# A change to a kernel

A Trainium2 kernel in Tile. Each change is traced through the code before it is run; then its result is given, and at the end why.

## The inputs

From the reference program:

~~~python
D_MODEL = 2048
BATCH = 1
SEQ = 256
DEPTH = 1
GRID_W = 64
D_MIX = D_MODEL
NH_A = 4
DH_A = D_MIX // 2 // NH_A
W_A = NH_A * DH_A
NH_B = 8
DH_B = (D_MIX - W_A) // NH_B
W_B = NH_B * DH_B
CHUNK = 64
WIN_ROWS_MAX = 8
WIN_COLS = 16
D_FF = ((8 * D_MODEL // 3 + 255) // 256) * 256
CONV_W = 3
N_MOD = 6
N_GATES = 4 * NH_A
IN_SIZES = (W_A, W_A, W_A, W_A, N_GATES, W_B, W_B, W_B)
IN_COLS = sum(IN_SIZES)
IN_SPLITS = tuple(int(s) for s in np.cumsum(IN_SIZES)[:-1])
EPS = 1e-6
DEPTH_2 = 2
N_MIXERS = 2
N_A = (DEPTH_2 + N_MIXERS - 1) // N_MIXERS
N_B = DEPTH_2 // N_MIXERS
NORM_EPS = 1e-6
SGU_BLOCK = 128
SGU_WIDTH = 2 * D_MODEL
SGU_GROUPS = 16
SGU_GROUP_DIM = SGU_WIDTH // SGU_GROUPS
MLA_HEADS = 16
Q_LORA_RANK = 448
KV_LORA_RANK = 512
QK_NOPE_DIM = 128
QK_ROPE_DIM = 64
V_HEAD_DIM = 128
MLA_WIDTH = MLA_HEADS * V_HEAD_DIM
ROPE_THETA = 10000.0
Q_BLOCK = 128
_drawn_inputs = setup_inputs
def setup_inputs(seed=0):
    out = dict(first_inputs(seed))
    for name, value in second_inputs(seed + 1).items():
        if name != "x":
            out[name + "_2"] = value
    return out
def setup_inputs(seed=0):
    import zlib
    import numpy as np
    out = dict(_drawn_inputs(seed))
    spreads = {}
    factors = {'g_norm1': 8.0,
     'g_head_a': 8.0,
     'rpb': 8.0,
     'g_norm2': 8.0,
     'conv_b': 8.0,
     'ada_b_2': 3.246,
     'post_g_2': 2.752,
     'sgu_norm_g_2': 6.012,
     'sgu_b_s_2': 5.077,
     'mla_q_norm_g_2': 8.0,
     'mla_kv_norm_g_2': 3.817}
    for name, (base, spread) in spreads.items():
        noise = np.random.default_rng([zlib.crc32(name.encode()), seed]).standard_normal(out[name].shape)
        drawn = base * np.exp(spread * noise) if base else spread * noise
        out[name] = __import__('jax').numpy.asarray(drawn.astype(out[name].dtype))
    for name, factor in factors.items():
        out[name] = (out[name] * factor).astype(out[name].dtype)
    return out
~~~

## The kernel

This version passes the check below. Parts that the changes do not touch are left out, as marked.

~~~python
from contextlib import ExitStack
import numpy as np
import concourse.bass as bass
import concourse.tile as tile
from concourse import mybir
from concourse._compat import with_exitstack
F32 = mybir.dt.float32
F32R = mybir.dt.float32r
AF = mybir.ActivationFunctionType
ALU = mybir.AluOpType
AX = mybir.AxisListType
PSUM = bass.MemoryType.PSUM
P = 128
S = 256
NB = 2
D = 2048
KD = D // P
DFF = 5632
KF = DFF // P
NCOL = 1024
KSUB = 2
UNITS = ((0, 1), (1, 1)) + tuple((k, 2) for k in range(2, 16, 2))
CHUNKS = ((0, 1), (1, 1), (2, 2), (4, 2), (6, 4), (10, 6))
LOOK = 2
DIRECT = 10
PIN = True
FILL = 0.0
DELAY = 1
ZB = 4
ZFROM = 0
ZSTEPS = 1
EPS = 1e-6
EXP_SET = "natural_log_exp_and_others"
C_ID, C_UP, C_LO, C_WIN, C_COS, C_SIN, C_REV, C_ALL = 0, 128, 256, 384, 448, 512, 576, 704
class Pinned:
    def __init__(self, tc, engine, state):
        self.tc, self.engine, self.state = tc, engine, state
    def __getattr__(self, name):
        f = getattr(self.engine, name)
        def call(*args, **kw):
            traced = self.tc.nc.cur_bb.bb.instructions
            n = len(traced)
            r = f(*args, **kw)
            if self.state["on"]:
                last = self.state["last"]
                for i in traced[n:]:
                    key = str(i.engine)
                    if key in last:
                        self.tc.add_manual_dep(i, last[key], ORDER, reason="order")
                    last[key] = i.name
            return r
        return call
ORDER = mybir.DependencyInfo(mybir.DependencyClass.NoSync, mybir.DependencyReason.DATA)
def constants():
    c = np.zeros((P, C_ALL), np.float32)
    r = np.arange(P)
    c[:, C_ID:C_ID + P] = np.eye(P)
    c[:, C_UP:C_UP + P] = r[:, None] <= r[None, :]
    c[:, C_LO:C_LO + P] = r[:, None] >= r[None, :]
    col = np.arange(64)
    first = np.clip(col - 8, 0, 48)[::-1]
    inside = (col[None, :] >= first[:, None]) & (col[None, :] < first[:, None] + 16)
    c[:, C_REV:C_REV + P] = np.kron(np.eye(2), np.eye(64)[::-1])
    c[:, C_WIN:C_WIN + 64] = np.tile(np.where(inside, 0.0, 1e30), (2, 1))
    inv = np.float32(10000.0) ** (-np.arange(0, 64, 2, dtype=np.float32) / np.float32(64))
    ang = (np.arange(S, dtype=np.float32)[:, None] * inv[None, :]).astype(np.float32)
    for b in range(NB):
        c[:, C_COS + 32 * b:C_COS + 32 * b + 32] = np.cos(ang[b * P:(b + 1) * P])
        c[:, C_SIN + 32 * b:C_SIN + 32 * b + 32] = np.sin(ang[b * P:(b + 1) * P])
    return c
@with_exitstack
def net(ctx: ExitStack, tc: tile.TileContext, I, out: bass.AP, until=None):
    nc = tc.nc
    pin = {"on": False, "last": {}}
    V, A, T, SY = (Pinned(tc, e, pin) for e in (nc.vector, nc.scalar, nc.tensor, nc.sync))
    G = nc.gpsimd
    def pinned(on):
        pin["on"] = on
        pin["last"].clear()
    def pool(name, bufs=1, stack=ctx, **kw):
        return stack.enter_context(tc.tile_pool(name=name, bufs=bufs, **kw))
    keep = pool("keep")
    wp = pool("wp")
    sm = pool("sm")
    ps = pool("ps", space=PSUM)
    def mm_bank():
        return ps.tile([P, 512], F32, tag="mm", name="mm", bufs=4)
    def at_bank():
        return ps.tile([P, 512], F32, tag="at", name="at", bufs=2)
    def ms_bank():
        return ps.tile([P, 512], F32, tag="ms", name="ms", bufs=2)
    def small(n, tag, bufs=4):
        return sm.tile([P, n], F32, tag=tag, name=tag, bufs=bufs)
    st_pool = [None]
    def stage8():
        return st_pool[0].tile([P, NB, NCOL], F32, tag="b8", name="b8", bufs=1)
    def stage4():
        return st_pool[0].tile([P, NB, 512], F32, tag="b4", name="b4", bufs=2)
    def scratch_hT():
        return keep.tile([P, 4, D], F32, tag="hT", name="scr")
    def w512(tag="w512", bufs=4):
        return sm.tile([P, 512], F32, tag=tag, name=tag, bufs=bufs)
    s1 = ctx.enter_context(ExitStack())
    s1m = pool("s1m", stack=s1)
    f8 = st_pool[0] = pool("f8", stack=s1)
    def slot(tag, shape, name, dt=F32):
        return f8.tile(shape, dt, tag=tag, name=name, bufs=1)
    A.preload_act_table_set(EXP_SET)
    cst = keep.tile([P, C_ALL], F32, name="cst")
    vecT = keep.tile([P, 352 + 32], F32, name="vecT")
    x = keep.tile([P, NB, D], F32, name="x")
    ones = keep.tile([P, P], F32, name="ones")
    mhalf = keep.tile([P, 8], F32, name="mhalf")
    adaT = keep.tile([P, 12, KD], F32, name="adaT")
    biasT = keep.tile([P, 12, KD], F32, name="biasT")
    cond = keep.tile([P, 2 * KD], F32, name="cond")
    mods = keep.tile([P, 5, KD], F32, name="mods")
    ident = cst[:, C_ID:C_ID + P]
    flip = cst[:, C_REV:C_REV + P]
    ones_r = keep.tile([P, P], F32R, name="ones_r")
    V.memset(ones, 1.0)
    V.tensor_copy(ones_r, ones)
    V.memset(mhalf, -0.5)
    rows = slot("f0", [P, 16, P], "rows")
    brows = rows[0:96, 4:6]
    G.memset(rows[:, 0:4], 0.0)
    SY.dma_start(out=rows[0:16, 3, :], in_=I["c"].rearrange("o (k p) -> (o k) p", p=P))
    SY.dma_start(out=rows[16:32, 3, :], in_=I["c_2"].rearrange("o (k p) -> (o k) p", p=P))
    SY.dma_start(out=cst, in_=I["cst"])
    def fm(name, row0, blk, n, width=P, src=None):
        src = I[name] if src is None else src
        SY.dma_start(out=rows[row0:row0 + n, blk, 0:width], in_=src)
    flat = lambda n, p=P: I[n].rearrange("o (k p) -> (o k) p", p=p)
    def load_first():
        SY.dma_start(out=brows[:, 0, :], in_=flat("b_ada"))
        fm("g_norm1", 0, 0, 16, src=flat("g_norm1"))
        fm("g_norm2", 16, 0, 16, src=flat("g_norm2"))
        fm("pre_g_2", 32, 0, 32, src=flat("pre_g_2"))
        fm("g_head_a", 64, 0, 8, src=flat("g_head_a"))
    def load_second():
        SY.dma_start(out=brows[:, 1, :], in_=flat("ada_b_2"))
        cw = I["conv_w"][0].rearrange("j (k p) -> (j k) p", p=P)
        fm("cw", 0, 1, 128, src=cw[0:128])
        fm("cw", 0, 2, 4, src=cw[128:132])
        fm("cb", 4, 2, 44, src=flat("conv_b"))
    def load_third():
        fm("pg", 48, 2, 32, src=flat("post_g_2"))
        fm("ng", 80, 2, 16, src=I["sgu_b_s_2"][0])
        fm("kv", 96, 2, 4, src=flat("mla_kv_norm_g_2"))
        fm("qn", 100, 2, 4, width=112, src=flat("mla_q_norm_g_2", 112))
    def transpose_first():
        pt = ms_bank()
        T.transpose(pt[:, 0:96], brows[:, 0, :], ident[0:96, 0:96])
        T.transpose(pt[:, 96:168], rows[0:72, 0, :], ident[0:72, 0:72])
        V.tensor_copy(biasT[:, 0:6, :].rearrange("p s k -> p (s k)"), pt[:, 0:96])
        V.tensor_copy(vecT[:, 0:72], pt[:, 96:168])
    def transpose_rest():
        pt = ms_bank()
        T.transpose(pt[:, 0:96], brows[:, 1, :], ident[0:96, 0:96])
        T.transpose(pt[:, 96:224], rows[:, 1, :], ident)
        T.transpose(pt[:, 224:328], rows[0:104, 2, :], ident[0:104, 0:104])
        V.tensor_copy(biasT[:, 6:12, :].rearrange("p s k -> p (s k)"), pt[:, 0:96])
        V.tensor_copy(vecT[:, 112:344], pt[:, 96:328])
    def vec(r0, n, blk=0):
        base = (0, 112, 240)[blk] + r0
        return vecT[:, base:base + n]
    pc = ms_bank()
    T.transpose(pc[:, 0:32], rows[0:32, 3, :], ident[0:32, 0:32])
    cT = small(32, "s32")
    V.tensor_copy(cT, pc[:, 0:32])
    e32 = small(32, "s32")
    A.activation(e32, cT, AF.Exp, scale=-1.0)
    V.tensor_scalar(out=e32, in0=e32, scalar1=1.0, scalar2=None, op0=ALU.add)
    V.reciprocal(e32, e32)
    V.tensor_mul(cond, cT, e32)
    def raw_tile():
        return wp.tile([P, KSUB * NCOL], F32, tag="raw", name="raw", bufs=4)
    ada_sets = [("w_ada", 0, j, 0) for j in range(6)] + [("ada_w_2", l, j, 16) for l in range(2) for j in range(3)]
    def ada_products(sets, c0, width, new_raw):
        wn, l, j, k0 = ada_sets[sets[0]]
        ns = len(sets)
        acc = wp.tile([P, NCOL], F32, tag="acc", name="acc", bufs=2)[:, 0:ns * width]
        kpp = KSUB * NCOL // (ns * width)
        src = I[wn][l, :, j * D:(j + ns) * D].rearrange("(k p) (s n) -> p k s n", p=P, s=ns)[:, :, :, c0:c0 + width]
        for kp in range(KD // kpp):
            raw = new_raw()
            for s in range(ns):
                SY.dma_start(out=raw.rearrange("p (k s n) -> p k s n", k=kpp, s=ns)[:, :, s],
                             in_=src[:, kp * kpp:(kp + 1) * kpp, s])
            for k in range(kpp):
                kb = kp * kpp + k
                cs = cond[:, k0 + kb:k0 + kb + 1]
                rk = raw[:, k * ns * width:(k + 1) * ns * width]
                if kb == 0:
                    V.tensor_scalar(out=acc, in0=rk, scalar1=cs, scalar2=None, op0=ALU.mult)
                else:
                    V.scalar_tensor_tensor(out=acc, in0=rk, scalar=cs, in1=acc, op0=ALU.mult, op1=ALU.add)
                if kb < KD - 1:
                    yield "load" if k == kpp - 1 else "product"
        return acc
    def ada_fold(acc):
        pf = ms_bank()
        nb = acc.shape[1] // P
        for b in range(nb):
            T.matmul(pf[:, b:b + 1], lhsT=acc[:, b * P:(b + 1) * P], rhs=ones[:, 0:1], start=True, stop=True)
        return pf[:, 0:nb]
    def ada_store(pf, sets, c0):
        ns, s0 = len(sets), sets[0]
        nb = pf.shape[1] // ns
        cs = slice(c0 // P, c0 // P + nb)
        V.tensor_tensor(out=adaT[:, s0:s0 + ns, cs], in0=pf.rearrange("p (s n) -> p s n", s=ns),
                        in1=biasT[:, s0:s0 + ns, cs], op=ALU.add)
    def ada_unit(si, c0):
        steps = ada_products([si], c0, NCOL, raw_tile)
        while True:
            try:
                if next(steps) == "load":
                    yield
            except StopIteration as done:
                ada_store(ada_fold(done.value), [si], c0)
                yield
                return
    def ada_gen():
        for si in range(2, len(ada_sets)):
            for half in range(2):
                yield from ada_unit(si, half * NCOL)
    ada = ada_gen()
    ada_state = {"done": 0, "credit": 0.0}
    def ada_step():
        try:
            next(ada)
            ada_state["done"] += 1
        except StopIteration:
            pass
    def ada_until(nsets):
        while ada_state["done"] < (nsets - 2) * 16:
            ada_step()
    def stage(total, rate, first=5.0, last=7.0):
        ada_state.update(rate=rate, at=0.0, first=first, last=total - last, credit=0.0)
    def tick(amount):
        ada_state["at"] += amount
        if ada_state["first"] <= ada_state["at"] <= ada_state["last"]:
            ada_state["credit"] += amount * ada_state["rate"]
            while ada_state["credit"] >= 1.0:
                ada_state["credit"] -= 1.0
                ada_step()
    def per_load(nn):
        return 4 if nn <= 512 else 2
    def load_piece(W, ks, i, m, n0, nn):
        r0, pr = ks[i]
        raw = raw_tile()[0:pr, 0:m * nn]
        SY.dma_start(out=raw.rearrange("p (k n) -> p k n", k=m),
                     in_=W[r0:r0 + m * pr, n0:n0 + nn].rearrange("(k p) n -> p k n", p=pr))
        return raw
    def split(src):
        pr, n = src.shape
        hi = wp.tile([P, NCOL], F32R, tag="hi", name="hi", bufs=3)[0:pr, 0:n]
        lo = wp.tile([P, NCOL], F32R, tag="lo", name="lo", bufs=3)[0:pr, 0:n]
        A.copy(hi, src)
        V.tensor_tensor(out=lo, in0=src, in1=hi.bitcast(F32), op=ALU.subtract)
        return hi, lo
    def products(hi, lo, kb0, acts, nn, nb, banks, first, last):
        pr = hi.shape[0]
        for b in range(NB):
            bs = slice(b * P, (b + 1) * P)
            for k, (xh, xl) in enumerate(acts):
                for w, a, st, sp in ((hi, xh, kb0 + k == first, False), (lo, xh, False, False),
                                     (hi, xl, False, kb0 + k == last)):
                    for c in range(nn // nb):
                        T.matmul(banks[b][c][:, 0:nb], lhsT=a[0:pr, bs], rhs=w[:, k * nn + c * nb:k * nn + (c + 1) * nb],
                                 start=st, stop=sp)
    def products_direct(w, kb0, acts, nn, nb, banks, first, last):
        pr = w.shape[0]
        for b in range(NB):
            for k, a in enumerate(acts):
                for c in range(nn // nb):
                    T.matmul(banks[b][c][:, 0:nb], lhsT=a[0:pr, b * P:(b + 1) * P],
                             rhs=w[:, k * nn + c * nb:k * nn + (c + 1) * nb], start=kb0 + k == first, stop=kb0 + k == last)
    def piece(W, ks, i, m, n0, nn, nb, banks, lhs, gi, first, last):
        raw = load_piece(W, ks, i, m, n0, nn)
        u = max(1, per_load(nn) // KSUB)
        for k0 in range(0, m, u):
            ku = min(u, m - k0)
            hi, lo = split(raw[:, k0 * nn:(k0 + ku) * nn])
            acts = [lhs(i + k0 + k, gi) for k in range(ku)]
            products(hi, lo, i + k0, acts, nn, nb, banks, first, last)
        tick(m * nn / (KSUB * NCOL))
    def new_banks(nn, nb):
        return [[mm_bank() for _ in range(nn // nb)] for _ in range(NB)]
    def side_banks():
        return [[at_bank()] for _ in range(NB)]
    def stream_steps(W, ks, groups, lhs, evac):
        for gi, (n0, nn, nb) in enumerate(groups):
            banks = new_banks(nn, nb)
            per = per_load(nn)
            for i in range(0, len(ks), per):
                piece(W, ks, i, min(per, len(ks) - i), n0, nn, nb, banks, lhs, gi, 0, len(ks) - 1)
                if i + per < len(ks):
                    yield
            evac(gi, n0, banks)
            yield
    def stream(*args):
        for _ in stream_steps(*args):
            pass
    def kblocks(rows_, p=P):
        return [(i * p, p) for i in range(rows_ // p)]
    def cgroups(c0, n, width=512, nb=512):
        return [(c0 + i * width, width, nb) for i in range(n // width)]
    def split_lhs(spool, srcT, order=None, pair=None):
        have = {}
        def get(i, gi):
            if i % 2 == 0:
                kb = order[i] if order else i
                if pair is None:
                    h = spool.tile([P, 2, S], F32R, tag="sh", name="sh", bufs=3)
                    l = spool.tile([P, 2, S], F32R, tag="sl", name="sl", bufs=3)
# ... lines 317 to 325 left out
    def row_bc(cols, dst):
        n = cols.shape[1]
        ch = sm.tile([P, 2, n], F32R, tag="ch", name="ch", bufs=2)
        V.tensor_copy(ch[:, 0], cols)
        V.tensor_tensor(out=ch[:, 1], in0=cols, in1=ch[:, 0].bitcast(F32), op=ALU.subtract)
        for c in range(0, n, 4):
            pt = ms_bank()
            for part in range(2):
                dg = sm.tile([P, 512], F32R, tag="w512", name="dg", bufs=4)
# ... lines 335 to 339 left out
    def row_load(src, n0, n, dst):
        SY.dma_start(out=dst, in_=bass.AP(tensor=src.tensor, offset=n0, ap=[[0, P], [1, n]]))
    def rsqrt_mean(dst, sums, n, width):
        V.tensor_scalar(out=dst, in0=sums, scalar1=1.0 / n, scalar2=EPS, op0=ALU.mult, op1=ALU.add)
        G.tensor_tensor(out=dst, in0=dst, in1=mhalf[:, 0:width], op=ALU.pow)
    def ssq_acc(src, acc):
        j = w512("junk", 1)
        A.activation(j[:, 0:src.shape[-1]], src, AF.Square, accum_out=acc)
    def fold(parts):
        s = small(2, "s2")
        V.tensor_reduce(out=s, in_=parts, axis=AX.X, op=ALU.add)
        return s
    def to_hT(r, a, b, hh, hl, chunks=tuple((4 * c, 4) for c in range(4))):
        for k0, kn in chunks:
            xs = sm.tile([P, NB, 512], F32, tag="xs", name="xs", bufs=2)
# ... lines 355 to 372 left out
    def new_hT():
        h = keep.tile([P, 2, KD, S], F32R, tag="hT", name="hT")
        return h[:, 0], h[:, 1]
    def scale_plus_one(dst, sc, g):
        V.scalar_tensor_tensor(out=dst, in0=sc, scalar=1.0, in1=g, op0=ALU.add, op1=ALU.mult)
    def evac_tm(banks, dst, nb=512, scale=None):
        for t in range(NB):
            for c, bk in enumerate(banks[t]):
                d = dst[:, t, c * nb:(c + 1) * nb]
                if scale is not None:
                    A.mul(d, bk[:, 0:nb], scale)
                elif c % 2:
                    V.tensor_copy(d, bk[:, 0:nb])
                else:
                    A.copy(d, bk[:, 0:nb])
    def transpose_pair(src, col, width=P, perm=None):
        pt = ms_bank()
        for k in range(2):
            for t in range(NB):
                T.transpose(pt[0:width, k * S + t * P:][:, :P], src[:, t, col + k * width:][:, :width], perm or ident)
        return pt
    def finish(t):
        with ExitStack():
            for b in range(NB):
                SY.dma_start(out=out[0, b * P:(b + 1) * P, :], in_=t[:, b, :])
    raws = [0]
    def head_raw():
        raws[0] += 1
        return slot(f"h{raws[0] % 3}", [P, KSUB * NCOL], "hraw")
# ... lines 402 to 404 left out
    def load_x():
        for t in range(NB):
            SY.dma_start(out=x[:, t, :], in_=I["x"][0, t * P:(t + 1) * P, :])
        load_first()
        transpose_first()
        parts = small(8, "ssq")
        for t in range(NB):
            for c in range(4):
                ssq_acc(x[:, t, c * 512:(c + 1) * 512], parts[:, t * 4 + c:t * 4 + c + 1])
        rsqrt_mean(r1, fold(parts.rearrange("p (t c) -> p t c", t=NB)), D, 2)
    def unit_cost(ui):
        return 16 * (0.1 + UNITS[ui][1] * 0.27)
    accs = {}
    def unit_products(ui):
        k0, kn = UNITS[ui]
        accs[ui] = yield from ada_products([0, 1], k0 * P, kn * P, head_raw)
    def unit_scaled(ui):
        k0, kn = UNITS[ui]
        xs = sm.tile([P, NB, 256], F32, tag="xs", name="xs", bufs=2)
        for t in range(NB):
            V.tensor_scalar(out=xs[:, t, 0:kn * P], in0=x[:, t, k0 * P:(k0 + kn) * P], scalar1=r1[:, t:t + 1],
                            scalar2=None, op0=ALU.mult)
        return xs
    def unit_folds(ui, xs):
        k0, kn = UNITS[ui]
        pf = ada_fold(accs.pop(ui))
        pt = ms_bank()
        for k in range(kn):
            for t in range(NB):
                T.transpose(pt[:, k * S + t * P:][:, :P], xs[:, t, k * P:(k + 1) * P], ident)
        return pf, pt
    def unit_modulates(ui, pf, pt):
        k0, kn = UNITS[ui]
        qs = slice(k0, k0 + kn)
        ada_store(pf, [0, 1], k0 * P)
        scale_plus_one(mods[:, 0, qs], adaT[:, 1, qs], vec(0, 16)[:, qs])
        h3 = hf[:, k0 % 8:k0 % 8 + kn, :] if k0 < DIRECT else w512().rearrange("p (k s) -> p k s", k=2)[:, 0:kn]
        for k in range(kn):
            A.activation(h3[:, k, :], pt[:, k * S:(k + 1) * S], AF.Identity,
                         scale=mods[:, 0, k0 + k:k0 + k + 1], bias=adaT[:, 0, k0 + k:k0 + k + 1])
        A.copy(hh[:, qs, :], h3)
        return h3
    def unit_ends(ui, h3):
        k0, kn = UNITS[ui]
        V.tensor_tensor(out=hl[:, k0:k0 + kn, :], in0=h3, in1=hh[:, k0:k0 + kn, :].bitcast(F32), op=ALU.subtract)
    W = I["w_in"][0]
    env = {}
    SLOTS = {"vb": "f0", "va": "f0", "qaT": "f1", "kaT": "h0", "catA": "h0", "catB": "h1", "kbT": "h2", "hA": "h2",
             "qbT": "h3"}
    def fm_tile(name):
        if name not in env:
            env[name] = slot(SLOTS[name], [P, 8, S], name)
        return env[name]
    def tm_tile(name):
        return slot(SLOTS[name], [P, NB, NCOL], name)
    def lhs_h(i, gi):
        return hh[:, i, :], hl[:, i, :]
    def to_fm(st, name, first, n, scale=None, perm=None):
        dstT = fm_tile(name)
        for k in range(0, n, 2):
            pt = transpose_pair(st, k * P, perm=perm)
            dst = dstT[:, first + k:first + k + 2, :].rearrange("p k s -> p (k s)")
            if scale is not None:
                A.mul(dst, pt, scale)
            else:
                (A.copy if k % 4 else V.tensor_copy)(dst, pt)
    def evac_fm(name, first=0):
        def go(gi, n0, banks):
            st = stage4()
            evac_tm(banks, st)
            to_fm(st, name, first + 4 * gi, 4)
        return go
    QS_B = -P ** -0.5
    pinned(PIN)
    first = unit_products(0)
    next(first)
    load_x()
    for _ in first:
        pass
    unit_ends(0, unit_modulates(0, *unit_folds(0, unit_scaled(0))))
    load_second()
    load_third()
    kb_s = [stage4(), stage4()]
    qk_s = slot("f1", [P, 2, NB, 512], "qk")
    qb_s, ka_s = qk_s[:, 0], qk_s[:, 1]
    vb_s = []
    def vb_tile():
        if not vb_s:
            vb_s.append(tm_tile("vb"))
        return vb_s[0]
    def kb_done():
        for c in range(2):
            to_fm(kb_s[c], "kbT", 4 * c, 4)
    sets = {"A": [(5136, NCOL, lambda c: kb_s[c], kb_done),
                  (4624, 512, lambda c: qb_s, lambda: to_fm(qb_s, "qbT", 4, 4, QS_B, flip))],
            "B": [(6160, NCOL, lambda c: vb_tile()[:, :, c * 512:(c + 1) * 512], lambda: None),
                  (1024, 512, lambda c: ka_s, lambda: to_fm(ka_s, "kaT", 0, 4))]}
    slots = []
    for ci, (k0, kn) in enumerate(CHUNKS):
        for turn, s_ in enumerate("BA" if ci % 2 else "AB"):
            opens = turn == 1 or ci == 0
            closes = turn == 0 or ci == len(CHUNKS) - 1
            for g, (n0, nn, dst, done) in enumerate(sets[s_]):
                per, u = per_load(nn), per_load(nn) // KSUB
                for i in range(k0, k0 + kn, per):
                    m = min(per, k0 + kn - i)
                    for kk in range(0, m, u):
                        ku = min(u, m - kk)
                        slots.append(dict(g=(s_, g), n0=n0, nn=nn, dst=dst, done=done, i=i, m=m, kk=kk, ku=ku,
                                          first=k0 if opens else -1, last=k0 + kn - 1 if closes else -1,
                                          opens=opens and i + kk == k0, closes=closes and i + kk + ku == k0 + kn,
                                          final=ci == len(CHUNKS) - 1, cost=ku * nn / NCOL))
    raw_of, hl_of, banks_of, parked = {}, {}, {}, set()
    def convert(j):
        if j < len(slots):
            s = slots[j]
            if s["kk"] == 0:
                raw_of[s["g"]] = load_piece(W, kblocks(D), s["i"], s["m"], s["n0"], s["nn"])
            src = raw_of[s["g"]][:, s["kk"] * s["nn"]:(s["kk"] + s["ku"]) * s["nn"]]
            hl_of[j] = src if s["i"] < DIRECT else split(src)
    def park(s):
        for t in range(NB):
            for c, bk in enumerate(banks_of[s["g"]][t]):
                d = s["dst"](c)[:, t, :]
                if s["g"] in parked:
                    V.tensor_tensor(out=d, in0=d, in1=bk, op=ALU.add)
                else:
                    A.copy(d, bk)
        parked.add(s["g"])
        if s["final"]:
            s["done"]()
    due = [min(j for j, s in enumerate(slots) if s["i"] + s["kk"] + s["ku"] > k0) - 3 for k0, _ in UNITS]
    started, current, tails, scaled, spent = 1, None, [], {}, 0.0
    for j in range(LOOK):
        convert(j)
    for j, s in enumerate(slots):
        def finish_tails():
            for tail in tails:
                ui, stage_, v = tail
                if stage_ == 1:
                    tail[1:] = [2, unit_modulates(ui, *v)]
                elif stage_ == 2:
                    unit_ends(ui, v)
                    tail[1:] = [3, None]
                    if ui == 1:
                        transpose_rest()
        pace = 0.0
        for u in range(1, len(UNITS)):
            todo = sum(unit_cost(q) for q in range(1, u + 1)) - spent
            room = sum(q["cost"] for q in slots[j:max(due[u], j) + 1])
            pace = max(pace, todo / room)
        direct = s["i"] < DIRECT
        busy_ = (0.0 if direct else 1.2 * s["cost"]) + (2.5 * s["cost"] if j and slots[j - 1]["closes"] else 0) + 0.6 * len(tails)
        budget = max(pace * s["cost"], FILL * (s["cost"] * (5.8 if direct else 4.4) - busy_)) - 0.05
        ended = []
        todo_ = [lambda: convert(j + LOOK), finish_tails]
        while budget > 0 and (started < len(UNITS) or current):
            if current is None:
                current = (started, unit_products(started))
                scaled[started] = unit_scaled(started)
                started += 1
            ui, steps = current
            if next(steps, "end") == "end":
                ended.append(ui)
                current = None
            if todo_:
                todo_.pop(0)()
            budget -= unit_cost(ui) / 16
            spent += unit_cost(ui) / 16
        for f in todo_:
            f()
        tails = [t for t in tails if t[1] < 3]
        if s["opens"]:
            banks_of[s["g"]] = side_banks() if s["g"][1] else new_banks(s["nn"], 512)
        kb = s["i"] + s["kk"]
        ends = (s["nn"], 512, banks_of[s["g"]], s["first"], s["last"])
        w = hl_of.pop(j)
        if s["i"] < DIRECT:
            products_direct(w, kb, [hf[:, (kb + k) % 8, :] for k in range(s["ku"])], *ends)
        else:
            products(*w, kb, [lhs_h(kb + k, 0) for k in range(s["ku"])], *ends)
        for ui in ended:
            tails.append([ui, -DELAY, None])
        for tail in tails:
            if tail[1] == 0:
                tail[1:] = [1, unit_folds(tail[0], scaled.pop(tail[0]))]
            elif tail[1] < 0:
                tail[1] += 1
        if s["closes"]:
            if s["final"] and s["g"][0] == "B":
                pinned(False)
            park(s)
    vb = vb_tile()
    stage(48, 1.07, 1.0, 2.0)
    rpb = I["rpb"]
    kbT, qbT, catB = env["kbT"], env["qbT"], fm_tile("catB")
    def neighbours(h):
        bt = s1m.tile([P, 6, 64], F32, tag="w256", name="bt", bufs=3)
        for half in range(2):
            SY.dma_start(out=bt[half * 64:half * 64 + 64],
                         in_=bass.AP(tensor=rpb.tensor, offset=(h * 15 + 5 - half) * 31 - 48,
                                     ap=[[1, 64], [31, 6], [1, 64]]))
        V.tensor_tensor(out=bt, in0=cst[:, C_WIN:C_WIN + 64].unsqueeze(1).to_broadcast([P, 6, 64]), in1=bt,
                        op=ALU.subtract)
        sc = at_bank()
        for b in range(NB):
            T.matmul(sc[:, b * S:(b + 1) * S], lhsT=qbT[:, h, b * P:(b + 1) * P], rhs=kbT[:, h, :], start=True, stop=True)
        sb = w512()
        mx = small(2, "mx")
        sr = small(2, "sr")
        for b in range(NB):
            bs = slice(b * S, (b + 1) * S)
            V.tensor_tensor_reduce(out=sb[:, bs], in0=sc[:, bs],
                                   in1=bt[:, 2 - 2 * b:6 - 2 * b, :].rearrange("p a c -> p (a c)"),
                                   scale=1.0, scalar=3e38, op0=ALU.add, op1=ALU.min, accum_out=mx[:, b:b + 1])
            A.activation(sb[:, bs], sb[:, bs], AF.Exp, scale=-1.0, bias=mx[:, b:b + 1], accum_out=sr[:, b:b + 1])
        V.reciprocal(sr, sr)
        pp = at_bank()
        for b in range(NB):
            bs = slice(b * S, (b + 1) * S)
            V.tensor_scalar(out=sb[:, bs], in0=sb[:, bs], scalar1=sr[:, b:b + 1], scalar2=None, op0=ALU.mult)
            for s in range(NB):
                T.transpose(pp[:, s * S + b * P:][:, :P], sb[:, b * S + s * P:][:, :P], flip)
        pT = w512()
        A.copy(pT, pp)
        po = at_bank()
        for s in range(NB):
            T.matmul(po[:, 0:S], lhsT=vb[:, s, h * P:(h + 1) * P], rhs=pT[:, s * S:(s + 1) * S],
                     start=s == 0, stop=s == 1)
        V.tensor_copy(catB[:, h, :], po[:, 0:S])
    for h in range(4, 8):
        neighbours(h)
    bg = keep.tile([P, 16], F32, name="bg")
    gt = keep.tile([P, NB, 4, 4], F32, name="gt")
    SY.dma_start(out=bg, in_=bass.AP(tensor=I["b_gates"].tensor, offset=0, ap=[[0, P], [1, 16]]))
    def evac_gates(gi, n0, banks):
        if gi == 0:
            for t in range(NB):
                V.tensor_tensor(out=gt[:, t].rearrange("p a b -> p (a b)"), in0=banks[t][0][:, 0:16], in1=bg, op=ALU.add)
            env["qb0"] = stage4()
        st = env["qb0"]
        for t in range(NB):
            if gi == 0:
                A.copy(st[:, t, 0:248], banks[t][0][:, 16:264])
            else:
                V.tensor_copy(st[:, t, 248:512], banks[t][0][:, 0:264])
        if gi == 1:
            to_fm(st, "qbT", 0, 4, QS_B, flip)
    stream(W, kblocks(D), cgroups(4096, 528, 264, 264), lhs_h, evac_gates)
    def gate_prep():
        f = gt[:, :, 1::2, :]
        li = gt[:, :, 0::2, :]
        sh = lambda t: t.rearrange("p (t d h) -> p t d h", t=NB, d=2)
        lf = keep.tile([P, 16], F32, name="lf")
        bc = keep.tile([P, 16], F32, name="bc")
        gs = keep.tile([P, 16], F32, name="gs")
        em = keep.tile([P, 16], F32, name="em")
        a = small(16, "s16")
        V.scalar_tensor_tensor(out=sh(a), in0=f, scalar=-1.0, in1=f, op0=ALU.mult, op1=ALU.max)
        A.activation(a, a, AF.Exp, scale=-1.0)
        A.activation(a, a, AF.Ln, bias=1.0)
        V.scalar_tensor_tensor(out=sh(lf), in0=f, scalar=0.0, in1=sh(a), op0=ALU.min, op1=ALU.subtract)
        up, lo = cst[:, C_UP:C_UP + P], cst[:, C_LO:C_LO + P]
        pb = ms_bank()
        col = lambda t, d: slice((t * 2 + d) * 4, (t * 2 + d) * 4 + 4)
        T.matmul(pb[:, col(0, 0)], lhsT=up, rhs=lf[:, col(0, 0)], start=True, stop=True)
        T.matmul(pb[:, col(1, 0)], lhsT=ones, rhs=lf[:, col(0, 0)], start=True, stop=False)
        T.matmul(pb[:, col(1, 0)], lhsT=up, rhs=lf[:, col(1, 0)], start=False, stop=True)
        T.matmul(pb[:, col(1, 1)], lhsT=lo, rhs=lf[:, col(1, 1)], start=True, stop=True)
        T.matmul(pb[:, col(0, 1)], lhsT=ones, rhs=lf[:, col(1, 1)], start=True, stop=False)
        T.matmul(pb[:, col(0, 1)], lhsT=lo, rhs=lf[:, col(0, 1)], start=False, stop=True)
        V.tensor_copy(bc, pb[:, 0:16])
        V.tensor_tensor(out=sh(gs), in0=li, in1=sh(bc), op=ALU.subtract)
        pr = ms_bank()
        for d in range(2):
            for t in range(NB):
                T.transpose(pr[0:4, d * S + t * P:][:, :P], gs[:, col(t, d)], ident)
        ncm = s1m.tile([4, 2, S], F32, name="ncm")
        pt = ms_bank()
        for d in range(2):
            cur = sm.tile([4, 2 * S], F32, tag="w512", name="scan", bufs=4)
            G.memset(cur, -3e38)
            off = P + (0 if d else 0)
            V.tensor_copy(cur[:, off:off + S], pr[0:4, d * S:(d + 1) * S])
            k = 1
            while k < S:
                nxt = sm.tile([4, 2 * S], F32, tag="w512", name="scan", bufs=4)
                G.memset(nxt, -3e38)
                src = off - k if d == 0 else off + k
                V.tensor_tensor(out=nxt[:, off:off + S], in0=cur[:, off:off + S], in1=cur[:, src:src + S], op=ALU.max)
                cur = nxt
                k *= 2
            for t in range(NB):
                T.transpose(pt[:, col(t, d)], cur[:, off + t * P:off + (t + 1) * P], ident[0:4, 0:4])
            V.tensor_scalar(out=ncm[:, d, :], in0=cur[:, off:off + S], scalar1=-1.0, scalar2=None, op0=ALU.mult)
        V.tensor_tensor(out=em, in0=bc, in1=pt[:, 0:16], op=ALU.add)
        A.activation(em, em, AF.Exp, scale=-1.0)
        return gs, ncm, em
    gs, ncm, em = gate_prep()
    for h in range(4):
        neighbours(h)
    stream(W, kblocks(D), [(1536, 512, 512)], lhs_h, evac_fm("kaT", 4))
    stream(W, kblocks(D), cgroups(0, NCOL), lhs_h, evac_fm("qaT"))
    kaT, qaT = env["kaT"], env["qaT"]
    va = tm_tile("va")
    stream(W, kblocks(D), cgroups(2048, NCOL), lhs_h,
           lambda gi, n0, bk: evac_tm(bk, va[:, :, gi * 512:(gi + 1) * 512]))
    hA = tm_tile("hA")
    hs = keep.tile([P, 4, NB], F32, name="hs")
    rh = keep.tile([P, 4, NB], F32, name="rh")
    for h in range(4):
        nbc = at_bank()
        for d in range(2):
            T.matmul(nbc[:, d * S:(d + 1) * S], lhsT=ident[0:4, h:h + 1].to_broadcast([4, P]), rhs=ncm[:, d, :], start=True, stop=True)
        sT = at_bank()
        for s in range(NB):
            for k in range(2):
                T.matmul(sT[:, s * S:(s + 1) * S], lhsT=kaT[:, 2 * h + k, s * P:(s + 1) * P], rhs=qaT[:, 2 * h + k, :],
                         start=k == 0, stop=k == 1)
        pm = {}
        for d in range(2):
            for s in range(NB):
                full = d == s
                t0, tn = (0, S) if full else (s * P, P)
                e = s1m.tile([P, 384], F32, tag="w256", name="e", bufs=3)
                gcol = (s * 2 + d) * 4 + h
                V.tensor_scalar(out=e[:, 0:tn], in0=nbc[:, d * S + t0:d * S + t0 + tn], scalar1=gs[:, gcol:gcol + 1],
                                scalar2=0.0, op0=ALU.add, op1=ALU.min)
                A.activation(e[:, 0:tn], e[:, 0:tn], AF.Exp)
                dg = e[:, s * P - t0:s * P - t0 + P]
                sign = 1 if d == 0 else -1
                G.affine_select(out=dg, in_=dg, pattern=[[sign, P]], compare_op=ALU.is_ge, fill=0.0, base=0,
                                channel_multiplier=-sign)
                p_ = s1m.tile([P, S], F32, tag="pm", name="pm", bufs=4)
                V.scalar_tensor_tensor(out=p_[:, 0:tn], in0=sT[:, s * S + t0:s * S + t0 + tn], scalar=1.0 / 16.0,
                                       in1=e[:, 0:tn], op0=ALU.mult, op1=ALU.mult)
                for t in range(NB):
                    if t0 <= t * P < t0 + tn:
                        pm[d, s, t] = p_[:, t * P - t0:t * P - t0 + P]
        num = sm.tile([P, NB, 2, 256], F32, tag="xs", name="num", bufs=2)
        den = small(4, "den").rearrange("p (t d) -> p t d", t=NB)
        pd = ms_bank()
        for t in range(NB):
            for d in range(2):
                src = [s for s in range(NB) if (d, s, t) in pm]
                for i, s in enumerate(src):
                    T.matmul(pd[:, 2 * t + d:2 * t + d + 1], lhsT=pm[d, s, t], rhs=ones[:, 0:1], start=i == 0,
                             stop=i == len(src) - 1)
        V.tensor_copy(den.rearrange("p t d -> p (t d)"), pd[:, 0:4])
        for t in range(NB):
            pn = ms_bank()
            for d in range(2):
                src = [s for s in range(NB) if (d, s, t) in pm]
                for i, s in enumerate(src):
                    T.matmul(pn[:, d * 256:(d + 1) * 256], lhsT=pm[d, s, t], rhs=va[:, s, h * 256:(h + 1) * 256],
                             start=i == 0, stop=i == len(src) - 1)
            A.copy(num[:, t].rearrange("p d e -> p (d e)"), pn)
        q = sm.tile([P, NB, 2], F32, tag="q4", name="q4", bufs=2)
        V.scalar_tensor_tensor(out=q, in0=den, scalar=-1.0, in1=den, op0=ALU.mult, op1=ALU.max)
        V.tensor_tensor(out=q, in0=q, in1=em.rearrange("p (t d h) -> p t d h", t=NB, d=2)[:, :, :, h], op=ALU.max)
        V.reciprocal(q, q)
        for t in range(NB):
            ht = hA[:, t, h * 256:(h + 1) * 256]
            V.tensor_scalar(out=ht, in0=num[:, t, 0, :], scalar1=q[:, t, 0:1], scalar2=None, op0=ALU.mult)
            V.scalar_tensor_tensor(out=ht, in0=num[:, t, 1, :], scalar=q[:, t, 1:2], in1=ht, op0=ALU.mult,
                                   op1=ALU.add)
            ssq_acc(ht, hs[:, h, t:t + 1])
        rsqrt_mean(rh[:, h], hs[:, h], 256, 2)
    def evac_oa(gi, n0, banks):
        st = stage4()
        catA = fm_tile("catA")
        for t in range(NB):
            o = w512()
            A.activation(o, banks[t][0], AF.Sigmoid)
            for h2 in range(2):
                h = 2 * gi + h2
                V.scalar_tensor_tensor(out=st[:, t, h2 * 256:(h2 + 1) * 256], in0=hA[:, t, h * 256:(h + 1) * 256],
                                       scalar=rh[:, h, t:t + 1], in1=o[:, h2 * 256:(h2 + 1) * 256],
                                       op0=ALU.mult, op1=ALU.mult)
        for k in range(0, 4, 2):
            pt = transpose_pair(st, k * P)
            for j in range(2):
                kb = 4 * gi + k + j
                A.mul(catA[:, kb, :], pt[:, j * S:(j + 1) * S], vec(64 + kb, 1))
    stream(W, kblocks(D), cgroups(3072, NCOL), lhs_h, evac_oa)
    catA = env["catA"]
    if until == "cat":
        for b, cx in enumerate((catA, catB)):
            SY.dma_start(out=out[0, b * P:(b + 1) * P, :], in_=cx.rearrange("p k s -> p (k s)"))
        return
    def residual(gate, sums, sums2=None, g2=None):
        def go(gi, n0, banks):
            for t in range(NB):
                for c, bk in enumerate(banks[t]):
                    n = n0 + c * 512
                    xc = x[:, t, n:n + 512]
                    tmp = w512()
                    V.tensor_tensor(out=tmp, in0=bk, in1=gate[:, n:n + 512], op=ALU.mult)
                    V.tensor_tensor(out=xc, in0=xc, in1=tmp, op=ALU.add)
                    i = t * 4 + n // 512
                    ssq_acc(xc, sums[:, i:i + 1])
                    if g2 is not None:
                        V.tensor_tensor(out=xc, in0=xc, in1=g2[:, n:n + 512], op=ALU.mult)
                        ssq_acc(xc, sums2[:, i:i + 1])
        return go
    def flat8(t):
        return t.rearrange("p t n -> p (t n)")
    def reordered(W_, order):
        return [(kb * P, P) for kb in order]
    order = list(range(8, 16)) + list(range(8))
    parts = small(8, "ssq")
    def cat_pair(kb):
        return (catA if kb < 8 else catB)[:, kb % 8:kb % 8 + 2, :]
    def pair_slot(j):
        t = slot(("f0", "f1", "h3")[j % 3], [P, 2, 4, S], "pair", F32R)
        return t[:, 0, 0:2], t[:, 1, 0:2]
    get = split_lhs(None, cat_pair, order, pair_slot)
    gate = scratch_hT()[:, 0]
    W = I["w_out"][0]
    def gates_ready(gi, n0, banks):
        if gi == 0:
            ada_until(3)
            row_bc(adaT[:, 2], gate)
        residual(gate, parts)(gi, n0, banks)
    stream(W, reordered(W, order), cgroups(0, D), get, gates_ready)
    s1.close()
    if until == "x1":
        return finish(x)
    ada_until(5)
    stage(132, 0.42)
    r2 = small(2, "s2")
    rsqrt_mean(r2, fold(parts.rearrange("p (t c) -> p t c", t=NB)), D, 2)
# ... lines 837 to 841 left out
    glu = glu_p.tile([P, KF, S], F32, name="glu")
# ... lines 843 to 863 left out
    def evac_u(gi, n0, banks):
        nch = len(banks[0])
        st = stage4()
        evac_tm(banks, st)
        for k in range(0, 4 * nch, 2):
            fb = n0 // P + k
            pt = transpose_pair(st, k * P)
            gl = glu[:, fb:fb + 2, :].rearrange("p k s -> p (k s)")
            V.tensor_tensor(out=gl, in0=gl, in1=pt, op=ALU.mult)
    W = I["w_up"][0]
# ... lines 874 to 890 left out
        def evac_down(gi, n0, banks):
            if gi == 0:
                ada_until(6)
                row_bc(adaT[:, 5], gate)
            residual(gate, parts, parts2, gfin)(gi, n0, banks)
# ... lines 896 to 905 left out
    rf = keep.tile([P, 2], F32, name="rf")
# ... lines 907 to 916 left out
    SW = 4096
    s1 = ctx.enter_context(ExitStack())
    sg = pool("sg", stack=s1)
    v = sg.tile([P, NB, SW], F32, name="v")
    wsT = sg.tile([P, 16, P], F32, name="wsT")
    stats = sg.tile([P, NB, 8, 6], F32, name="stats")
    s2 = s1.enter_context(ExitStack())
    st_pool[0] = pool("st3", stack=s2)
    def spatial_weights():
        ws = stage8().rearrange("p t n -> p (t n)").rearrange("p (g s) -> p g s", g=16)
        SY.dma_start(out=ws, in_=I["sgu_w_s_2"][0].rearrange("g t s -> t g s"))
        G.memset(ws[0:64, :, 64:128], 0.0)
        for g in range(0, 16, 4):
            pt = ms_bank()
            for j in range(4):
                T.transpose(pt[:, j * P:(j + 1) * P], ws[:, g + j, :], ident)
            A.copy(wsT[:, g:g + 4, :].rearrange("p g t -> p (g t)"), pt)
    def evac_v(gi, n0, banks):
        for t in range(NB):
            n = n0 - SW
            A.activation(v[:, t, n:n + 512], banks[t][0], AF.Gelu)
            V.bn_stats(out=stats[:, t, n // 512, :], in_=v[:, t, n:n + 512])
        if gi == 0:
            spatial_weights()
    W = I["sgu_w_in_2"][0]
# ... lines 942 to 967 left out
    def evac_mul(func, c0):
        def go(gi, n0, banks):
            for t in range(NB):
                for c, bk in enumerate(banks[t]):
                    n = n0 - c0 + c * 512
                    o = w512()
                    A.activation(o, bk, func)
                    V.tensor_tensor(out=v[:, t, n:n + 512], in0=v[:, t, n:n + 512], in1=o, op=ALU.mult)
        return go
# ... lines 977 to 979 left out
    yT = keep.tile([P, 32, S], F32, tag="hT", name="yT")
# ... lines 981 to 989 left out
        def go(gi, n0, banks):
            if gi == 0:
                ada_until(nsets)
                gm = small(16, "gm", 2)
                V.tensor_tensor(out=gm, in0=gsrc, in1=psrc, op=ALU.mult)
                row_bc(gm, gp)
            for t in range(NB):
                for c, bk in enumerate(banks[t]):
                    n = n0 + c * 512
                    ssq_acc(bk, sums[:, t * 4 + n // 512:t * 4 + n // 512 + 1])
                    V.tensor_tensor(out=yb[:, t, n:n + 512], in0=bk, in1=gp[:, n:n + 512], op=ALU.mult)
        def end(sums_x):
            ry = small(2, "s2")
            rsqrt_mean(ry, fold(sums.rearrange("p (t c) -> p t c", t=NB)), D, 2)
            for t in range(NB):
                for c in range(4):
                    xc = x[:, t, c * 512:(c + 1) * 512]
                    V.scalar_tensor_tensor(out=xc, in0=yb[:, t, c * 512:(c + 1) * 512], scalar=ry[:, t:t + 1], in1=xc,
                                           op0=ALU.mult, op1=ALU.add)
                    if sums_x is not None:
                        ssq_acc(xc, sums_x[:, t * 4 + c:t * 4 + c + 1])
                    else:
                        SY.dma_start(out=out[0, t * P:(t + 1) * P, c * 512:(c + 1) * 512], in_=xc)
# ... lines 1013 to 1036 left out
    oT = ml.tile([P, 16, S], F32, name="oT")
    krT = ml.tile([P, 2, S], F32, name="krT")
    mk = ml.tile([P, S], F32, name="mk")
    cos = cst[:, C_COS:C_COS + 64].rearrange("p (b i) -> p b i", b=NB)
    sin = cst[:, C_SIN:C_SIN + 64].rearrange("p (b i) -> p b i", b=NB)
    def rope(dst, src):
        n = src.shape[2]
        cb = cos.unsqueeze(2).to_broadcast([P, NB, n, 32])
        sb = sin.unsqueeze(2).to_broadcast([P, NB, n, 32])
        a, b = src[:, :, :, 0:32], src[:, :, :, 32:64]
        for half, (f0, f1, op) in enumerate(((cb, sb, ALU.subtract), (sb, cb, ALU.add))):
            tmp = ml.tile([P, NB, 4, 32], F32, tag="rope", name="rope", bufs=2)
            tn, d = tmp[:, :, 0:n, :], dst[:, :, :, half * 32:(half + 1) * 32]
            V.tensor_tensor(out=d, in0=a, in1=f0, op=ALU.mult)
            V.tensor_tensor(out=tn, in0=b, in1=f1, op=ALU.mult)
            V.tensor_tensor(out=d, in0=d, in1=tn, op=op)
    cqhl = ml.tile([P, 2, 4, S], F32R, name="cqhl")
    ckhl = ml.tile([P, 2, 4, S], F32R, name="ckhl")
    def evac_lat(gi, n0, banks):
# ... lines 1056 to 1058 left out
        if gi == 0:
            env["lat"] = lat.tile([P, NB, NCOL], F32, name="lat")
# ... lines 1061 to 1072 left out
        kr2 = ml.tile([P, NB, P], F32, tag="kr2", name="kr2", bufs=1)
# ... lines 1074 to 1094 left out
    def evac_z(gi, n0, banks):
        st = stage4()
        for t in range(NB):
            A.activation(st[:, t, :], banks[t][0], AF.Silu)
        for k in range(0, 4, 2):
            pt = transpose_pair(st, k * P)
            kb = (n0 - 1024) // P + k
            o2 = oT[:, kb:kb + 2, :].rearrange("p k s -> p (k s)")
            if kb < ZB:
                (A.copy if k % 4 else V.tensor_copy)(o2, pt)
            else:
                V.tensor_tensor(out=o2, in0=o2, in1=pt, op=ALU.mult)
# ... lines 1107 to 1110 left out
    heads = pool("heads", stack=s2)
    stream(W_in, kblocks(D), cgroups(1024, ZB * P), lhs_h, evac_z)
    def lhs_of(hl_):
        return lambda i, gi: (hl_[:, 0, i, :], hl_[:, 1, i, :])
    QS = float(192 ** -0.5)
    A.preload_act_table_set(EXP_SET)
    def projections(hg):
        qT = heads.tile([P, 2, S], F32, tag="qT", name="qT", bufs=2)
        kT = heads.tile([P, 2, S], F32, tag="kT", name="kT", bufs=2)
        vv = heads.tile([P, NB, 2, P], F32, tag="vv", name="vv", bufs=2)
        qrT = heads.tile([P, S], F32, tag="qrT", name="qrT", bufs=2)
        def evac_q(gi, n0, banks):
# ... lines 1123 to 1126 left out
            qr = ml.tile([P, NB, 2, 64], F32, tag="qr", name="qr", bufs=2)
# ... lines 1128 to 1137 left out
        def evac_kv(gi, n0, banks):
            st = sm.tile([P, NB, 2, P], F32, tag="xs", name="kst", bufs=2)
            for t in range(NB):
                b4 = banks[t][0].rearrange("p (h e d) -> p h e d", h=2, e=2)
                A.copy(st[:, t], b4[:, :, 0, :])
                V.tensor_copy(vv[:, t], b4[:, :, 1, :])
            pt = ms_bank()
            for k in range(2):
                for t in range(NB):
                    T.transpose(pt[:, k * S + t * P:][:, :P], st[:, t, k, :], ident)
            A.copy(kT.rearrange("p k s -> p (k s)"), pt)
# ... lines 1149 to 1172 left out
    def turned(e):
        pp = at_bank()
        for i in range(3):
            T.transpose(pp[:, i * P:(i + 1) * P], e[:, i * P:(i + 1) * P], ident)
        pT = w512()
        A.copy(pT[:, 0:3 * P], pp[:, 0:3 * P])
        return pT
    def values(h, vv, pT):
        po = ms_bank()
        T.matmul(po[:, 0:S], lhsT=vv[:, 0, h % 2, :], rhs=pT[:, 0:S], start=True, stop=False)
        T.matmul(po[:, P:S], lhsT=vv[:, 1, h % 2, :], rhs=pT[:, S:3 * P], start=False, stop=True)
        if h < ZB:
            V.tensor_tensor(out=oT[:, h, :], in0=oT[:, h, :], in1=po[:, 0:S], op=ALU.mult)
        else:
            A.copy(oT[:, h, :], po[:, 0:S])
    z_steps = stream_steps(W_in, kblocks(D), cgroups(1024 + ZB * P, (KD - ZB) * P), lhs_h, evac_z)
    ready = None
    for hg in range(9):
# ... lines 1191 to 1197 left out
        after = next(steps)
        if ready:
            for j in range(2):
                values(2 * hg - 2 + j, vv, pTs[j])
            if hg > ZFROM:
                for _ in range(ZSTEPS):
                    next(z_steps, None)
        ready = after
    for _ in z_steps:
# ... lines 1207 to 1221 left out
_INS = ["x", "c", "w_ada", "b_ada", "g_norm1", "w_in", "b_gates", "g_head_a", "rpb", "w_out", "g_norm2", "w_up",
# ... lines 1223 to 1225 left out
def kernel(**inputs):
# ... lines 1227 to 1230 left out
    for name in _INS + ["cst"]:
        a = constants() if name == "cst" else np.ascontiguousarray(inputs[name])
        arrays[f"in_{name}_dram"] = a
        args[name] = nc.dram_tensor(f"in_{name}_dram", a.shape, mybir.dt.from_np(a.dtype), kind="ExternalInput").ap()
    o = nc.dram_tensor("out_0_dram", (1, S, D), F32, kind="ExternalOutput").ap()
# ... lines 1236 to 1240 left out
~~~

## The check

Each version is built for the chip and then run in the instruction-level simulator with its race detector on. The run must end, and the outputs must be finite and agree with the reference within bounds. A version can fail by a data race, a semaphore race, a deadlock, NaN or inf, wrong values, a read of memory that it has not written, or a refusal by the build. The simulator fills memory that was never written with NaN and refuses most reads of bytes that still belong to an earlier tile. Tile gives a tile its slot at its first write; tiles of one tag take their slots in the order in which the code first writes them, while other ready work may be reordered; a deadlock over slots is found when the kernel is built.

## Change 1, to the kernel above

~~~diff
--- before.py
+++ after.py
@@ -26,7 +26,7 @@
 PIN = True
 FILL = 0.0
 DELAY = 1
-ZB = 4
+ZB = 8
 ZFROM = 0
 ZSTEPS = 1
 EPS = 1e-6
~~~

### Trace

1. The diff has one hunk: `ZB = 4` becomes 8. It reaches four printed places: the early `stream(W_in, kblocks(D), cgroups(1024, ZB * P), lhs_h, evac_z)`, the branch `if kb < ZB` in `evac_z`, the branch `if h < ZB` in `values`, and the groups of `z_steps`. The data touched is `oT` [P, 16, S], the "mm" banks, the "ms" bank of `transpose_pair`, and tag "b4". No shape or tag changes.

2. Early stream. `cgroups(1024, 1024)` gives (1024, 512, 512) and (1536, 512, 512). For n0 = 1024, `kb = (n0 - 1024) // P + k` is 0 and 2; for n0 = 1536 it is 4 and 6. All are below 8, so each pair takes `(A.copy if k % 4 else V.tensor_copy)(o2, pt)`. Blocks 0..7 of `oT` are written from z. A group uses 2 of the 4 "mm" banks and one "b4" tile of two, as before. Is any of the operands new in kind? No: `pt` is a [P, 512] fp32 PSUM bank and `o2` is [P, 512] fp32 in SBUF, read and written by ScalarE or VectorE.

3. Late groups. `cgroups(1024 + ZB * P, (KD - ZB) * P)` is `cgroups(2048, 1024)`, giving n0 = 2048 and 2560. The kb values are 8, 10 and then 12, 14. Together with step 2, columns 1024..3071 are covered once, so nothing is missing or doubled in the weights. These pairs take `V.tensor_tensor(out=o2, in0=o2, in1=pt, op=ALU.mult)`, which reads `oT` blocks that must already hold attention values.

4. Head side. For h = 0..7, `values` runs `V.tensor_tensor(out=oT[:, h, :], in0=oT[:, h, :], in1=po[:, 0:S], op=ALU.mult)` onto z written in step 2; that order is sound. For h = 8..15 it runs `A.copy(oT[:, h, :], po[:, 0:S])`, a plain overwrite. So blocks 8..15 need the copy first and the multiply by z afterwards.

5. Pace of `z_steps`. `per_load(512)` is 4 and there are 16 k-blocks, so pieces start at i = 0, 4, 8, 12. `if i + per < len(ks): yield` yields after the first three; the fourth `next` runs piece i = 12 and then `evac(gi, n0, banks)`. Hence every fourth step evacuates a group.

6. Loop by hand. At hg = 0 `ready` is None, assuming the unseen lines do not set it. At hg = 1 `values(0)` and `values(1)` are traced, then step 1, since `hg > ZFROM` and ZSTEPS is 1. At hg = 2, heads 2, 3 and step 2. At hg = 3, heads 4, 5 and step 3. At hg = 4, heads 6, 7 and step 4, which evacuates the first late group. At hg = 8, heads 14, 15 and step 8, which evacuates the second.

7. Does the old constant satisfy the same count? With 4, the first late group was kb 4..7, evacuated at hg = 4 right after heads 6 and 7 were copied. The second was kb 8..11 at hg = 8, and the third, 12..15, in the final `for _ in z_steps`. Each came after its heads, with no slack for the first.

8. With 8, step 4 evacuates kb 8..11 at hg = 4. The heads copied or multiplied so far are 0..7. Who wrote `oT[:, 8:10, :]` before that? The early stream stopped at block 7, and `values(8)` is first called at hg = 5. In the printed lines there is no writer. `in0=o2` therefore reads bytes of `oT` that this tile has never written: NaN if untouched, or bytes left by an earlier tile. Dependency tracking cannot repair this, because the code order itself puts the read before the write.

9. Consequence if the read were let through: heads 8..11 at hg = 5 and 6 run `A.copy(oT[:, h, :], ...)` over the product, so the gating by z is lost for those four heads. The result would be finite but wrong. The second group, kb 12..15 at hg = 8, follows heads 12..15 and is right.

10. Unseen lines: the loop head, `scores` and `projections` are left out, and they could only matter by initialising blocks 8..11 of `oT`. Nothing printed does that, and even then step 9 leaves wrong values. Space, slots and PSUM banks are unaffected: `z_steps` holds two "mm" banks across its yields as before, and has one group fewer.

11. Forecast: the first fault met is the VectorE multiply of kb = 8 at hg = 4, reading unwritten `oT` blocks, and it is certain from code order. The lost gate on heads 8..11 comes later. The run is expected to stop on a read of memory that was never written or still holds another tile's data.

Verdict before the run: it reads memory that it has not written, or goes out of bounds (chance of passing: 2 in 100).

### Result

The version read memory that it had not written, or went out of bounds.

~~~text
RuntimeError: Attempt to read data for sbuf tensor oT_15580 (id: 2584) accessed memory that's potentially conflicting with
  - v_10070 (line 920, id: 1675)
~~~

## Trying a fix

Step 8 found this: `oT_15580` (id 2584) is read in blocks 8..11 before any write, and the bytes still belong to `v_10070` (id 1675), allocated at line 920. The first late evacuation must follow heads 10 and 11 at hg = 6; `ZFROM` sets that and keeps `ZB = 8`.

~~~diff
--- before.py
+++ after.py
@@ -28,5 +28,5 @@
 DELAY = 1
 ZB = 8
-ZFROM = 0
+ZFROM = 2
 ZSTEPS = 1
 EPS = 1e-6
~~~

Steps now start at hg = 3, so the fourth comes at hg = 6, after heads 10 and 11, and multiplies blocks 8..11 already copied. Steps 5 and 6 fall at hg = 7 and 8; the final loop runs the last two, after heads 14 and 15. Two "mm" banks stay held across yields as before. The main risk is a slot conflict from the shifted steps in left-out lines, which seems small. Chance of passing: 92 in 100.

The patched version passed the check.

The run confirms that the later start suffices: with `ZFROM = 2` and `ZB = 8` kept, no multiply reads an unwritten block of `oT`; the patched version was not run on a chip. The patch cures the fault. `z_steps` starts two trips later, and its last two steps run after the loop. The first late group still has no spare trip, since it is evacuated in the trip that writes heads 10 and 11.

## Why change 1 failed

The rule comes from the code: `evac_z` may run `V.tensor_tensor(out=o2, in0=o2, in1=pt, op=ALU.mult)` on a block of `oT` only after `values` has written it. Before the change the count alone protected these lines: the first late group was blocks 4..7, whose last heads, 6 and 7, were done in the trip that evacuated it.

A chip would be harmed: in code order `A.copy(oT[:, h, :], po[:, 0:S])` overwrites the early product, so heads 8..11 lose their z gate.

The trace in hindsight. The forecast was right. Step 8 decided it, resting on the piece count of step 5 and the loop of step 6. The result settles step 8's open choice between untouched memory and an earlier tile's bytes: they were bytes of `v`. The message does not name the block; kb = 8 is likely. Step 6's assumption about `ready` fits the result, but the message does not show it. Step 9's second fault, the gate lost on heads 8..11, is absent from the patched version: there blocks 8..11 are evacuated after `values` has copied them, and blocks 12..15 after the loop.

To carry over. When a constant moves the split between blocks initialised early and blocks multiplied in place by an interleaved generator, count the generator's steps to each evacuation and compare the loop trip with the one that first writes those blocks.
